# A change to a kernel

A Trainium2 kernel in raw Bass. Each change is traced through the code before it is run; then its result is given, and at the end why.

## The inputs

From the reference program:

~~~python
D_MODEL = 2048
BATCH = 1
SEQ = 256
DEPTH = 2
EPS = 1e-6
POOL_WINDOWS = (2, 4, 8, 16)
POOL_GROUPS = len(POOL_WINDOWS)
POOL_WIDTH = D_MODEL // 2
POOL_GC = POOL_WIDTH // POOL_GROUPS
DSA_HEADS = 16
DSA_HEAD_DIM = 64
DSA_WIDTH = DSA_HEADS * DSA_HEAD_DIM
IDX_HEADS = 16
IDX_DIM = 64
DSA_MAX_TOPK = 256
Q_BLOCK = 128
SWA_Q_HEADS = 32
SWA_KV_HEADS = 4
SWA_HEAD_DIM = 64
SWA_WIDTH = SWA_Q_HEADS * SWA_HEAD_DIM
WINDOW = 128
NUM_BUCKETS = 32
MAX_DISTANCE = 1024
BIAS_HEADS = 32
EVEN_SPLITS = (POOL_WIDTH, POOL_WIDTH,
               DSA_WIDTH, DSA_HEAD_DIM, DSA_HEAD_DIM,
               DSA_WIDTH,
               IDX_HEADS * IDX_DIM, IDX_DIM, IDX_HEADS)
EVEN_IN = sum(EVEN_SPLITS)
EVEN_OUT_IN = POOL_WIDTH + DSA_WIDTH
ODD_SPLITS = (SWA_WIDTH, SWA_KV_HEADS * SWA_HEAD_DIM, SWA_KV_HEADS * SWA_HEAD_DIM, SWA_WIDTH)
ODD_IN = sum(ODD_SPLITS)
DEPTH_2 = 1
N_HEADS = 8
HEAD_DIM = 128
ATTN_W = N_HEADS * HEAD_DIM
MOBA_BLOCK = 256
MOBA_TOPK = 3
LRU_CONV = 4
def setup_inputs(seed=0):
    out = dict(first_inputs(seed))
    for name, value in second_inputs(seed + 1).items():
        if name != "x":
            out[name + "_2"] = value
    return out
def setup_inputs(seed=0):
    import zlib
    import numpy as np
    out = dict(_drawn_inputs(seed))
    spreads = {}
    factors = {'even_norm': 2.721,
     'even_pool_scale': 5.976,
     'even_q_gain': 8.0,
     'even_k_gain': 8.0,
     'odd_norm': 8.0,
     'odd_q_gain': 8.0,
     'odd_k_gain': 8.0,
     'odd_sinks': 8.775,
     'norm_mix_g_2': 12.13,
     'gate_b_2': 30.915,
     'rel_table_2': 200.0,
     'lru_ba_2': 200.0,
     'lru_bx_2': 200.0,
     'norm_mlp_g_2': 110.139,
     'final_g_2': 21.78,
     'lru_conv_b_2': 64.0,
     'lru_lambda_2': 26.472,
     'w_attn_o_2': 7.786,
     'lru_conv_w_2': 8.0,
     'lru_wa_2': 8.0,
     'lru_wx_2': 8.0,
     'w_lru_o_2': 8.0}
    for name, (base, spread) in spreads.items():
        noise = np.random.default_rng([zlib.crc32(name.encode()), seed]).standard_normal(out[name].shape)
        drawn = base * np.exp(spread * noise) if base else spread * noise
        out[name] = jnp.asarray(drawn.astype(out[name].dtype))
    for name, factor in factors.items():
        out[name] = (out[name] * factor).astype(out[name].dtype)
    return out
~~~

## The kernel

This version passes the check below. Parts that the changes do not touch are left out, as marked.

~~~python
import math
from contextlib import ExitStack, contextmanager
import numpy as np
import concourse.bass as bass
from concourse import mybir
F32 = mybir.dt.float32
F32R = mybir.dt.float32r
ALU = mybir.AluOpType
ACT = mybir.ActivationFunctionType
AX_X = mybir.AxisListType.X
P = 128
T = 256
D = 2048
NT = D // P
HALF = NT // 2
# ... lines 16 to 18 left out
SUB = 1024
AHEAD = 4
RING = 8
# ... lines 22 to 49 left out
WIDE = 512
ROUNDS = D // WIDE
LAST_SUBS = 4
WARM = 18
SMALL = {}
# ... lines 55 to 61 left out
class Count:
    def __init__(self, sem):
        self.sem, self.base, self.i, self.step = sem, 0, None, 0
    @property
    def value(self):
        return self.base if self.i is None else self.i * self.step + self.base
    def add(self, n=1):
        self.base += n
        return self.value
@contextmanager
def loop(eng, n, steps):
    starts = [c.base for c, _ in steps]
# ... lines 74 to 77 left out
    for (c, step), start in zip(steps, starts):
        assert c.base == start + step, (c.sem, c.base - start, step)
        c.base, c.i = start + n * step, None
class Attention:
# ... lines 82 to 96 left out
    def n_flushes(self, u):
        return sum(last for *_, last in self.units[:u])
# ... lines 99 to 104 left out
    def place(self, u, kt):
        chunk, qt, _ = self.units[u]
# ... lines 107 to 113 left out
    def high_at(self, u):
        last = u == len(self.units) - 1
        return self.gate_at(u) + (0 if last or (self.heads, u) in ((SWA_HEADS, 5), (SWA_HEADS, 9)) else 1)
# ... lines 117 to 124 left out
BEFORE = {}
# ... lines 126 to 131 left out
def build(nc, x_in, w_in, small_in_dram, tables_in, onehot_in, const_in, final_in, gate_in, out):
    n_subs = w_in.shape[0]
# ... lines 134 to 140 left out
    def view(name, shape, offset, dt=F32):
        return nc.alloc_sbuf_tensor_at(name, shape, dt, offset=offset)
    with ExitStack() as ctx:
        def sem(name):
            return ctx.enter_context(nc.semaphore(name))
        X = fixed("X", [P, NT, T])
        ring_at = place[0]
        RAW = fixed("RAW", [P, RING, SUB])
        WL = view("WL", [P, RING, SUB], ring_at, F32R)
        WH = fixed("WH", [P, AHEAD, SUB], F32R)
# ... lines 151 to 154 left out
        G2 = fixed("G2", [P, NT, 2, T], F32R)
        GH, GL = G2[:, :, 0, :], G2[:, :, 1, :]
        s_at = place[0]
        S = fixed("S", [P, 8 * HALF, T])
        small = fixed("small", [P, N_SMALL])
        ident = fixed("ident", [P, P])
        ones = fixed("ones", [P, P])
# ... lines 162 to 177 left out
        q_var = fixed("q_var", [P, 2, 16])
        gg = fixed("gg", [P, 2])
        def unit(k):
            return s_at + 4 * UNIT * k
# ... lines 182 to 210 left out
        XC2 = view("XC2", [P, HALF, 2, T], gunit(2), F32R)
        XCH, XCL = XC2[:, :, 0, :], XC2[:, :, 1, :]
# ... lines 213 to 215 left out
        LRU_M = S[:, 24:32, :]
        XC = S[:, 56:64, :]
        SP8 = view("SP8", [P, 8, HALF], rq_at)
        MIX = view("MIX", [P, 2, D], s_at)
# ... lines 220 to 225 stand in the diff
        GAIN = view("GAIN", [P, D], s_at + 4 * 48 * T)
        Y = view("Y", [P, 2, D], s_at + 4 * 16 * T)
        SQ_OUT = view("SQ_OUT", [P, 2 * ROUNDS, WIDE], h_at)
        PART = view("PART", [P, 2, ROUNDS], s_at + 4 * 12 * T)
        LAST_RS = view("LAST_RS", [P, 2, 4], s_at + 4 * 13 * T)
# ... lines 231 to 238 left out
        def gate_sums(gate, n):
            if gate == 0:
                return LOG[:, n // 2, (n % 2) * T:(n % 2 + 1) * T]
            return OP[:, (n % 2) * T:(n % 2 + 1) * T] if n >= 2 else PT[:, 2 * n:2 * n + 2, :].rearrange("p b q -> p (b q)")
        def halves_of(block):
            return GP[:, block % 2].rearrange("p (n h) t -> p n h t", h=2)
        raw_full = [sem(f"raw_full{k}") for k in range(RING)]
        hi_ready, lo_ready, subs_used = sem("hi_ready"), sem("lo_ready"), sem("subs_used")
        highs_used = sem("highs_used")
        psum_free, lo_taken = sem("psum_free"), sem("lo_taken")
        consts_in = sem("consts_in")
        first_left = sem("first_left")
        gain_in, small_in, sq0_ready = sem("gain_in"), sem("small_in"), sem("sq0_ready")
        x_in_sem = [sem(f"x_in{k}") for k in range(4)]
        hh_ready, hl_ready = sem("hh_ready"), sem("hl_ready")
        gh_ready, gl_ready = sem("gh_ready"), sem("gl_ready")
        sq_ready, ssq_done = sem("sq_ready"), sem("ssq_done")
        var_ready, std_ready = sem("var_ready"), sem("std_ready")
        gate_ready = sem("gate_ready")
        dve_step, pool_step, act_step = sem("dve_step"), sem("pool_step"), sem("act_step")
        consts_set = sem("consts_set")
        rows_done, rows_copied, rows_stored = sem("rows_done"), sem("rows_copied"), sem("rows_stored")
        bias_in = [sem("bias_in0"), sem("bias_in1")]
        idx_ready, idx_free, relu_used = sem("idx_ready"), sem("idx_free"), sem("relu_used")
        score_ready, score_causal = sem("score_ready"), sem("score_causal")
        log_ready, log_free = sem("log_ready"), sem("log_free")
        max_ready, p_ready = sem("max_ready"), sem("p_ready")
# ... lines 266 to 271 stand in the diff
        gate_b_in = [sem(f"gate_b_in{k}") for k in range(3)]
        q2_squared, q2_summed, q2_taken = sem("q2_squared"), sem("q2_summed"), sem("q2_taken")
        silu1, silu2, kv_head_ready = sem("silu1"), sem("silu2"), sem("kv_head_ready")
        once = {n: sem(n) for n in (
# ... lines 276 to 283 left out
        def _(sp):
            for k in range(AHEAD):
                sp.dma_start(X[:, 4 * k:4 * k + 4, :], x_in[:, 4 * k:4 * k + 4, :]).then_inc(x_in_sem[k], 16)
                sp.dma_start(RAW[:, k, :], w_in[k]).then_inc(raw_full[k], 16)
            for k in range(AHEAD, RING):
                sp.dma_start(RAW[:, k, :], w_in[k]).then_inc(raw_full[k], 16)
            with sp.Fori(1, n_subs // RING) as i:
                for k in range(RING):
                    sp.wait_ge(subs_used, RING * i + (k + 1 - RING))
                    sp.dma_start(RAW[:, k, :], w_in[RING * i + k]).then_inc(raw_full[k], 16)
# ... lines 294 to 301 left out
        def _(pe):
            sub, blk = Count(subs_used), Count(psum_free)
            pt_free = [None]
            def three(o, wh, wl, r2, start, stop):
                pe.matmul(o, wh, r2[:, 0, :], start=start, stop=False, skip_group_check=True)
                high = pe.matmul(o, wh, r2[:, 1, :], start=False, stop=False, skip_group_check=True)
                return high, pe.matmul(o, wl, r2[:, 0, :], start=False, stop=stop, skip_group_check=True)
            def by_halves(o, w, r, start, stop):
                for m in range(2):
# ... lines 311 to 319 stand in the diff
                elif blk.base >= 2:
                    pe.wait_ge(psum_free, blk.value - 1)
                blk.add()
                return blk.base - 1
            def gemm(R2, nkt=NT, k0=0, ready=None, tiles=None, tick=None, after={}, order=range(NT)):
                ps = halves_of(open_block())
                for group in [(j,) for j in range(nkt // 4)] if ready or tiles is not None else [range(nkt // 4)]:
                    for i, j in enumerate(group):
                        if ready is not None:
                            done, before, step = ready
                            pe.wait_ge(done, before + step * (j + 1))
                        pe.wait_ge(hi_ready, sub.value + i + 1)
                        wh = WH[:, (sub.base + i) % AHEAD].rearrange("p (k n) -> p k n", k=4)
                        for k in range(4):
                            if tiles is not None:
                                pe.wait_ge(hl_ready, tiles + 4 * j + k + 1)
                            for n in range(2):
                                mm = pe.matmul(ps[:, n], wh[:, k, n * P:(n + 1) * P], R2[:, k0 + order[4 * j + k]],
                                               start=(j == 0 and k == 0), stop=False, skip_group_check=True)
                        mm.then_inc(highs_used, 1)
# ... lines 340 to 346 stand in the diff
                                               R2[:, k0 + order[4 * j + k], 0, :], start=False,
                                               stop=(4 * j + k == nkt - 1), skip_group_check=True)
                        mm.then_inc(subs_used, 1)
                        sub.add()
                        if j in after:
# ... lines 352 to 358 stand in the diff
                                     start=start, stop=stop, skip_group_check=True)
                def highs(slot, j, h, k):
# ... lines 361 to 368 stand in the diff
                for j in range(n - LAST_SUBS if last else n):
                    if first is not None:
                        pe.wait_ge(gl_ready, first + j)
                    pe.wait_ge(hi_ready, sub.value + 1)
                    for k in range(2):
                        if tiles is not None:
                            pe.wait_ge(hl_ready, tiles + 2 * j + k + 1)
# ... lines 376 to 382 stand in the diff
                    sub.add()
                    if j in after:
                        after[j]()
# ... lines 386 to 393 stand in the diff
                            if h:
                                mm.then_inc(subs_used, 1)
                        if h == 0:
                            mm.then_inc(half_done, 1)
            def gemm_two(R2, tiles, waits, tick):
                places, n = [], 0
                for b, group in ((0, (0, 1)), (1, (0, 1)), (0, (2,)), (1, (2,)), (0, (3,)), (1, (3,))):
# ... lines 401 to 403 left out
                    for i, j in enumerate(group):
                        if b == 0:
                            pe.wait_ge(gl_ready, waits[j])
                        pe.wait_ge(hi_ready, sub.value + i + 1)
                        wh = WH[:, (sub.base + i) % AHEAD].rearrange("p (k n) -> p k n", k=4)
                        for k in range(4):
                            for m in range(2):
                                mm = pe.matmul(ps[:, m], wh[:, k, m * P:(m + 1) * P], R2[:, tiles[4 * j + k]],
                                               start=(j == 0 and k == 0), stop=False, skip_group_check=True)
                        mm.then_inc(highs_used, 1)
# ... lines 414 to 420 stand in the diff
                                               R2[:, tiles[4 * j + k], 0, :], start=False,
                                               stop=(j == 3 and k == 3), skip_group_check=True)
                        mm.then_inc(subs_used, 1)
                        sub.add()
            def gemm_pair(R2, tiles, waits, tick):
                halves, n = [], 0
                for b, pairs in ((0, range(6)), (1, range(6)), (0, (6, 7)), (1, (6, 7))):
                    if pairs[0] == 0:
                        halves.append(GP[:, open_block() % 2])
                    for j in pairs:
                        if b == 0 and j % 2 == 0:
# ... lines 432 to 438 stand in the diff
                                c = slice(m * P, (m + 1) * P)
                                high, mm = three(halves[b][:, m], wh[:, k, c], wl[:, k, c], R2[:, kt],
                                                 start=(j == 0 and k == 0 and m % 2 == 0), stop=(j == 7 and k == 1))
                        high.then_inc(highs_used, 1)
                        mm.then_inc(subs_used, 1)
                        sub.add()
                        tick(n)
                        n += 1
            def gemms(n, R2):
                with loop(pe, n, [(sub, 4 * AHEAD), (blk, 4)]):
                    for _ in range(4):
                        gemm(R2)
            def ssq(n):
                pe.wait_ge(sq_ready, n + 1)
                for k in range(1 if n else 2):
                    mm = pe.matmul(OP[:, 0:T], ones[:, :], SQACC[:, k, :], start=(k == 0), stop=(n > 0 or k == 1))
# ... lines 455 to 463 left out
            def attend(a, tick, q_of, k_of, v_of):
                u0, bank0, pk0, f0, _ = BEFORE[a]
                L = LBUF[a]
                for u, d, flush in reversed(a.due(tick)):
                    chunk, qt, _ = a.units[u]
# ... lines 469 to 480 left out
                for u, d, flush in reversed(a.due(tick)):
                    chunk, qt, _ = a.units[u]
# ... lines 483 to 506 left out
                for u, d, _ in reversed(a.due(tick)):
# ... lines 508 to 519 left out
            for _ in range(WARM):
                pe.matmul(OP[:, 0:P], ones[:, :], ones[:, :], start=True, stop=True)
            gemm(H2, tiles=0)
# ... lines 523 to 539 left out
            def tick1(n):
# ... lines 541 to 547 left out
                if n == 7:
                    pe.wait_ge(once["ksq1"], 1)
                    pe.wait_ge(rows_copied, 1)
                    pe.matmul(LOG[:, 0, 0:T], ones[0:HD, :], KSQ1[0:HD, :], start=True, stop=True)\
# ... lines 552 to 568 left out
                       lambda h, kt: V1[:, kt, HD:2 * HD])
            for b in range(20):
                gemm(H2, tick=lambda j: tick1(4 * b + j))
            for half in range(2):
                ps = GP[:, open_block() % 2]
# ... lines 574 to 580 stand in the diff
                            c = slice(n * P, (n + 1) * P)
                            kt = 4 * half + 2 * g + k
                            high, mm = three(ps[:, 2 * g + n], wh[:, g, k, c], wl[:, g, k, c], G2[:, kt],
                                       start=(k == 0 and n == 0), stop=(k == 1))
                high.then_inc(highs_used, 1)
                mm.then_inc(subs_used, 1)
                sub.add()
                tick1(L1_POOL + half)
            gemm_two(G2, L1_OUT_TILES, (2, 4, 5, 6), lambda n: tick1(L1_POOL + 2 + n))
            for _ in range(2):
                gemm(G2, order=L1_OUT_TILES)
            gemms(1, G2)
            gemm(H2, tiles=16)
            ssq(1)
            gemm(H2)
            def tick2(n):
# ... lines 597 to 599 left out
                if n == 4:
                    pe.wait_ge(once["ksq2"], 1)
                    pe.wait_ge(log_free, BEFORE[SWA][1])
                    for a in range(2):
                        r = slice(HD * a, HD * a + HD)
                        mm = pe.matmul(LOG[r, 0, :].rearrange("p (a t) -> p a t", a=2), ones[r, 0:HD],
# ... lines 606 to 625 left out
            gemm_pair(G2, range(NT), (8, 10, 12, 14), lambda n: tick2(64 + n))
            gemms(1, G2)
            by_token(H2, tiles=32, after={3: lambda: ssq(2)})
            by_token(H2)
# ... lines 630 to 635 left out
            def lru_gates(half):
                if half == 0:
                    pe.wait_ge(once["xc_lo"], 1)
                    pe.wait_ge(log_free, BEFORE[MOBA][1] + MOBA.n_banks(4))
                    pe.wait_ge(*pt_free[0])
                else:
                    pe.wait_ge(once["lru_taken"], 1)
                slot, low = take_sub()
# ... lines 644 to 650 stand in the diff
                sub.add()
            for b in range(20):
                gemm(H2, tick=lambda j: tick3(4 * b + j))
                if 4 * b + 4 in (L3_GATES, L3_GATES + 8):
                    lru_gates((4 * b + 4 - L3_GATES) // 8)
            for B2, k0, ready in ((G2, 0, (gl_ready, 18)), (G2, HALF, (gl_ready, 19))):
                with loop(pe, 2, [(sub, 3 * RING), (blk, 4)]):
                    for _ in range(2):
                        by_token(H2)
                        pe.wait_ge(*ready)
                        by_token(B2, 4, k0)
# ... lines 662 to 664 left out
            for q in range(ROUNDS):
                by_token(H2, after={3 + 2 * h: lambda h=h: turn_mix(q - 1, h) for h in range(2)} if q else {})
                pe.wait_ge(once["sc_lo1"], 1)
                by_token(SC2, 4)
            gemm(G2, ready=(gl_ready, 19, 2), after={h: lambda h=h: turn_mix(3, h) for h in range(2)})
            for b in range(3):
                gemm(G2)
            gemms(1, G2)
            gemm(H2, tiles=48)
# ... lines 674 to 677 left out
            turn(0)
            for n in range(1, 8):
                gemm(H2)
                turn(n)
# ... lines 682 to 698 stand in the diff
                    if sub.i is not None or sub.base >= AHEAD:
# ... lines 700 to 705 stand in the diff
            def block_splits(tick=None, subs=4):
                if tick:
                    for j in range(2):
                        tick(j)
# ... lines 710 to 715 left out
            def leave_low(subs):
                act.wait_ge(subs_used, used.add(subs))
                if blk.base:
                    act.wait_ge(psum_free, blk.value)
                blk.add()
                act.activation(LO[:, :, :], halves_of(blk.base - 1)[:, :, 1, :], ACT.Copy).then_inc(lo_taken, 1)
# ... lines 722 to 730 left out
            def h_hi(gain, t0, n, ready):
                act.wait_ge(*ready)
                for k in range(n):
                    act.activation(HH[:, bass.ds(t0 + k, 1), :], X[:, bass.ds(t0 + k, 1), :], ACT.Copy,
                                   scale=small[:, bass.ds(t0 + (SMALL[gain] + k), 1)]).then_inc(hh_ready, 1)
            def two_residual_blocks(gain, tick):
                splits(8, tick)
                for t0, subs, more in ((0, 7, 1), (2, 1, 3)):
                    used.add(subs)
                    blk.add()
                    h_hi(gain, t0, 2, (psum_free, blk.value))
# ... lines 742 to 744 left out
                h_hi(gain, 4, 2, (psum_free, blk.value))
                for t0 in range(6, NT, 2):
                    wide_splits(4)
                    h_hi(gain, t0, 2, (psum_free, blk.value))
            def paired_residual_blocks(gain, tick):
                wide_splits(14, tick)
                first = (psum_free, blk.value)
                splits(1)
                h_hi(gain, 0, 4, first)
# ... lines 754 to 756 left out
                second = (psum_free, blk.value)
# ... lines 758 to 762 left out
                h_hi(gain, 8, 2, (psum_free, blk.value))
                for t0 in (10, 12, 14):
                    wide_splits(4)
                    h_hi(gain, t0, 2, (psum_free, blk.value))
            def mix_hi(q, h):
                act.wait_ge(mix_turned, 2 * q + h + 1)
                act.activation(GH[:, 4 * q:4 * q + 4, h * P:(h + 1) * P], PT[:, :, :], ACT.Copy).then_inc(gh_ready, 1)
            def residual_blocks(gain):
                for b in range(8):
                    wide_splits(4, lambda j: mix_hi(3, j) if b == 0 and j < 2 else None)
                    h_hi(gain, 2 * b, 2, (psum_free, blk.value))
            def attend(a, tick):
                u0, _, pk0, f0, v0 = BEFORE[a]
# ... lines 776 to 778 left out
                for u, d, flush, chunk, qt, fl in due:
                    if d == 3:
# ... lines 781 to 783 left out
                        if a is SWA:
# ... lines 785 to 790 left out
                for u, d, flush, chunk, qt, fl in due:
                    if d == 5:
                        nk, c = P * (qt + 1), 4 * (chunk % a.per)
                        act.wait_ge(sums_ready, u0 + u + 1)
                        for h in range(4):
                            ins = act.activation(L[:, u % 2, h, 0:nk], L[:, u % 2, h, 0:nk], ACT.Copy,
                                                 scale=r_sums[:, c + h:c + h + 1])
                        ins.then_inc(p_scaled, 1)
                for u, d, flush, chunk, qt, fl in due:
                    turned = d - a.turn_at(u)
                    if turned in range(len(a.packs(u))):
# ... lines 802 to 809 left out
                        act.activation(pts[:, place, :].rearrange("p (b q) -> p b q", b=4), PT[:, :, :],
                                       ACT.Copy).then_inc(pt_taken, 1)
                    if flush == 1:
# ... lines 813 to 815 left out
                        act.activation(TF[:, :], OP[:, :], ACT.Copy).then_inc(ot_taken, 1)
                for u, d, flush, chunk, qt, fl in due:
                    if flush == a.high_at(u):
                        t0 = 4 * (a.n_flushes(u) // 2) + (HALF if a is DSA else 0)
                        act.wait_ge(ot_taken if a is MOBA else gated, fl + 1)
                        act.activation(GH[:, t0:t0 + 4, qt * P:(qt + 1) * P],
                                       TF[:, :].rearrange("p (b q) -> p b q", b=4), ACT.Copy).then_inc(gh_ready, 1)
            act.dma_start(small[:, 0:NT], small_in_dram[:, 0:NT]).then_inc(gain_in, 16)
            act.wait_ge(consts_set, 1)
            act.activation(gg[:, 0:1], ones[:, 0:1], ACT.Copy).then_inc(act_step, 1)
# ... lines 826 to 841 left out
            def tick1(n):
# ... lines 843 to 859 left out
                if n in L1_SILU:
                    half = L1_SILU.index(n)
                    act.wait_ge(psum_free, 15 + 2 * half)
                    g = S[:, 16 + 4 * half:20 + 4 * half, :]
                    act.activation(g, g, ACT.Silu).then_inc(silu1, 1)
                if n == L1_POOL - 5:
                    act.wait_ge(once["pooled"], 1)
                    act.activation(GH[:, 0:8, :], S[:, 0:8, :], ACT.Copy).then_inc(once["pooled_hi"], 1)
                if n in (L1_POOL - 2, L1_POOL):
                    half = n // L1_POOL
                    act.wait_ge(psum_free, L1_PROJ - 2 + 2 * half)
                    g = S[:, 32 + 4 * half:36 + 4 * half, :]
# ... lines 872 to 874 left out
            for half in range(2):
                wide_splits(1, lambda j: tick1(L1_POOL + half))
                act.wait_ge(psum_free, blk.value)
                act.activation(GH[:, 4 * half:4 * half + 4, :], S[:, 24 + 4 * half:28 + 4 * half, :], ACT.Copy)\
# ... lines 879 to 883 left out
            def tick2(n):
# ... lines 885 to 901 left out
                if n in L2_ROOT:
                    root(q_var[:, 0, :], q_var[:, 1, :])
# ... lines 904 to 911 left out
            with loop(act, 2, rounds):
                for _ in range(4):
                    block_splits()
            def lru_sigmoids(gate, half):
                dst, b = ((LRU_M, "ba"), (LRU_I, "bx"))[gate]
                for n in range(4):
                    t = 4 * half + n
                    ins = act.activation(dst[:, t, :], gate_sums(gate, n), ACT.Sigmoid, bias=col(b, t))
                return ins
            def sc_hi(half):
                act.wait_ge(once[f"sc_ready{half}"], 1)
                t = slice(4 * half, 4 * half + 4)
                act.activation(SCH[:, t, :], S[:, 16 + 4 * half:20 + 4 * half, :], ACT.Copy)\
                   .then_inc(once[f"sc_hi{half}"], 1)
            def tick3(n):
                attend(MOBA, n)
                if n == L3_CONV + 16:
                    act.wait_ge(once["xc_ready"], 1)
                    act.activation(XCH[:, :, :], XC, ACT.Copy).then_inc(once["xc_hi"], 1)
                if n == L3_CONV + 17:
                    act.wait_ge(once["abs_lam"], 1)
                    act.activation(SP8[:, 1, :], SP8[:, 0, :], ACT.Exp, scale=-1.0).then_inc(once["exp_lam"], 1)
                if n == L3_GATES:
                    act.wait_ge(subs_used, lru_subs[0])
# ... lines 936 to 938 left out
                if n == L3_GATES + 8:
                    act.wait_ge(subs_used, lru_subs[1])
# ... lines 941 to 945 left out
                if n in (L3_LRU - 1, L3_LRU):
                    for t in range(4 * (n - L3_LRU + 1), 4 * (n - L3_LRU + 2)):
                        ins = act.activation(LRU_A[:, t, :], LRU_M[:, t, :], ACT.Exp, scale=SP8[:, 6, t:t + 1])
# ... lines 949 to 951 left out
                if n == L3_LRU + 1:
                    for t in range(HALF):
                        act.activation(LRU_M[:, t, :], LRU_M[:, t, :], ACT.Tanh, scale=SP8[:, 7, t:t + 1])
                if n == L3_LRU + 2:
                    act.activation(LRU_A2[:, :, :], LRU_A[:, :, :], ACT.Square).then_inc(once["a_squared"], 1)
                if n == L3_LRU + 4:
                    act.wait_ge(once["m2_ready"], 1)
                    act.activation(LRU_M, LRU_M, ACT.Sqrt, scale=2.0 ** 100).then_inc(once["mult_ready"], 1)
# ... lines 960 to 963 left out
                if n == L3_LRU + 17:
                    act.wait_ge(once["lru_ready"], 1)
                    act.activation(GH[:, 8:16, :], S[:, 32:40, :], ACT.Copy).then_inc(gh_ready, 1)
# ... lines 967 to 969 left out
            for b in range(20):
                block_splits(lambda j: tick3(4 * b + j))
                if 4 * b + 4 in (L3_GATES, L3_GATES + 8):
                    splits(1)
                    used.add(1)
                    lru_subs.append(sub.base - AHEAD)
            sc_hi(1)
            def gates():
                act.wait_ge(psum_free, blk.value)
                act.activation(SG[:, :, :], SG[:, :, :], ACT.Sigmoid).then_inc(gate_ready, 1)
            for branch in range(2):
                with loop(act, 2, [(sub, 24), (blk, 4), (used, 24)] + [(c, 16 * 3) for c in raw]):
                    for _ in range(2):
# ... lines 983 to 985 left out
            for q in range(ROUNDS):
# ... lines 987 to 990 left out
            def hidden_hi(t0):
                act.wait_ge(psum_free, blk.value)
                act.activation(GH[:, bass.ds(t0, 2), :], UT, ACT.Square)
                act.activation(UU, UT, ACT.Square).then_inc(gh_ready, 1)
            def take_turned(n):
                q, h = n // 2, n % 2
                act.wait_ge(xt_ready, n + 1)
                act.activation(XT[:, h, WIDE * q:WIDE * q + WIDE].rearrange("p (b t) -> p b t", b=4), PT[:, :, :],
                               ACT.Copy).then_inc(xt_taken, 1)
# ... lines 1000 to 1002 left out
            for g in range(4):
# ... lines 1004 to 1015 left out
                            block_splits()
                            hidden_hi(8 * i + 2 * b)
                if g < 3:
                    with loop(act, 2, [(sub, 16), (blk, 2), (used, 16)] + [(c, 16 * 2) for c in raw]):
# ... lines 1020 to 1026 stand in the diff
                    last_square(q, h)
                    if q == ROUNDS - 1:
                        root(LAST_RS[:, h, 0:1], LAST_RS[:, h, 1:2])
                        act.wait_ge(last_rs, h + 1)
                        c = slice(2 * WIDE, 3 * WIDE)
                        act.activation(Y[:, h, c], Y[:, h, c], ACT.Copy, scale=LAST_RS[:, h, 2:3])\
                           .then_inc(third_ready, 1)
        @block.vector
        def _(dve):
            sub, used, blk = Count(lo_ready), Count(subs_used), Count(psum_free)
            hh, gh, gr, steps_n = Count(hh_ready), Count(gh_ready), Count(gate_ready), Count(dve_step)
# ... lines 1038 to 1047 stand in the diff
                    if tick:
                        tick(j)
            def block_splits(tick):
                tick(0)
                tick(1)
# ... lines 1053 to 1059 left out
            def block_done(n):
                dve.wait_ge(subs_used, used.add(n))
                blk.add()
                return GP[:, (blk.base - 1) % 2]
            def whole(dst, n=4):
# ... lines 1065 to 1067 left out
                return dve.tensor_tensor(dst, halves_of(blk.base - 1)[:, :, 0, :], LO[:, :, :], ALU.add)
# ... lines 1069 to 1105 left out
            def add_residual(t0, subs=4):
                block_done(subs)
                ps, s = halves_of(blk.base - 1), bass.ds(t0, 2)
                step(dve.tensor_tensor(X[:, s, :], ps[:, :, 0, :], X[:, s, :], ALU.add))
                dve.tensor_tensor(X[:, s, :], ps[:, :, 1, :], X[:, s, :], ALU.add).then_inc(psum_free, 1)
            def add_tokens(q, half=None):
                ps = block_done(8).rearrange("p (h n) t -> p h (n t)", h=2)
                for h in range(2):
                    x = XT[:, h, bass.ds(WIDE * q, WIDE)]
                    ins = dve.tensor_tensor(x, ps[:, h], x, ALU.add)
                    if half is not None and h == 0:
                        ins.then_inc(half, 1)
# ... lines 1118 to 1163 left out
            def attend(a, tick, scale, gate=None, mask=None):
                u0, bank0, pk0, f0, _ = BEFORE[a]
# ... lines 1166 to 1169 left out
                for u, d, flush, chunk, qt, fl in due:
                    if flush == a.high_at(u) + 1:
                        t0 = 4 * (a.n_flushes(u) // 2) + (HALF if a is DSA else 0)
                        q = slice(qt * P, (qt + 1) * P)
                        g_lo(GL[:, t0:t0 + 4, q], tf, GH[:, t0:t0 + 4, q])
                for u, d, flush, chunk, qt, fl in due:
                    if d == 4:
                        c = slice(4 * (chunk % a.per), 4 * (chunk % a.per) + 4)
                        dve.wait_ge(p_ready, u0 + u + 1)
                        if a is SWA:
# ... lines 1180 to 1182 left out
                for u, d, flush, chunk, qt, fl in due:
                    if gate is not None and flush == a.gate_at(u):
                        g = a.n_flushes(u) // 2
                        dve.wait_ge(gate, g + 1)
# ... lines 1187 to 1189 left out
                for u, d, flush, chunk, qt, fl in due:
                    if d == 1:
# ... lines 1192 to 1197 left out
                        for heads in a.banks(u):
                            dve.wait_ge(log_ready, bank + 1)
                            for m, h in enumerate(heads):
                                ins = dve.scalar_tensor_tensor(
                                    out=L[:, u % 2, h, 0:nk], in0=LOG[:, bank % 2, m * nk:(m + 1) * nk],
                                    scalar=scale(4 * chunk + h, qt), in1=B[:, gc % 2, h, nk - 1::-1],
# ... lines 1204 to 1207 left out
                        if mask is not None:
# ... lines 1209 to 1212 left out
                        if a is SWA:
# ... lines 1214 to 1231 left out
            dve.tensor_tensor(gg[:, 0:1], col("dsa_q"), col("dsa_k"), ALU.mult)
            step(dve.tensor_tensor(gg[:, 1:2], col("swa_q"), col("swa_k"), ALU.mult))
# ... lines 1234 to 1253 left out
            def tick1(n):
# ... lines 1255 to 1264 left out
                if n == 8:
                    rsqrt(LOG[:, 0, 0:T], HD, TF[:, 0:T], TF[:, T:], RK1[:, :], (once["ksq1_summed"], 1))
                    for a in range(2):
                        ins = dve.scalar_tensor_tensor(out=KT1[HD * a:HD * a + HD, :], in0=EA[0:HD, :],
                                                       scalar=gg[0:HD, 0:1], in1=RK1[0:HD, :], op0=ALU.mult,
# ... lines 1270 to 1290 left out
                attend(DSA, n, lambda h, qt: rq[:, 16 * qt + h:16 * qt + h + 1], gate=silu1,
# ... lines 1292 to 1300 left out
            for half in range(2):
                ps = block_done(1)
                dve.wait_ge(once["silu_pool"], half + 1)
                for k in range(4):
                    t = 4 * half + k
# ... lines 1306 to 1308 left out
                splits(1, lambda j: tick1(L1_POOL + half))
                t = slice(4 * half, 4 * half + 4)
                g_lo(GL[:, t, :], S[:, 24 + 4 * half:28 + 4 * half, :], GH[:, t, :])
# ... lines 1312 to 1317 left out
            def tick2(n):
# ... lines 1319 to 1326 left out
                if n in L2_HEADS:
                    k = L2_HEADS.index(n)
                    r = slice(HD * (k % 2), HD * (k % 2) + HD)
                    for a in range(2):
                        step(dve.scalar_tensor_tensor(out=K2[HD * a:HD * a + HD, k, :], in0=KV2[r, k // 2, :],
                                                      scalar=gg[r, 1:2], in1=RK2[r, k // 2, :], op0=ALU.mult,
                                                      op1=ALU.mult))
                    dve.sem_inc(kv_head_ready, 1)
                if n in L2_VAR:
                    j = L2_VAR.index(n)
                    variance(PT[:, 0, 0:16], HD, q_var[:, 0, :], (q2_summed, j + 1))
                    dve.wait_ge(var_ready, std.base + 1)
                    dve.sem_inc(q2_taken, 1)
                attend(SWA, n, lambda h, qt: rq[:, 16 * (h // 8) + 8 * qt + h % 8:16 * (h // 8) + 8 * qt + h % 8 + 1],
                       gate=silu2)
                if n - 2 in L2_SUMS:
                    j = L2_SUMS.index(n - 2)
                    y = rq[:, 16 * j:16 * j + 16]
                    rsqrt_of(q_var[:, 0, :], q_var[:, 1, :], y)
# ... lines 1346 to 1371 left out
            def taps(dst, src, t, name, n, bias=None):
                w = col(name, HALF * (n - 1) + t)
                if bias is None:
# ... lines 1375 to 1386 left out
            def sc_product(half):
                sb, conv = S[:, 16 + 4 * half:20 + 4 * half, :], S[:, 48 + 4 * half:52 + 4 * half, :]
                dve.wait_ge(psum_free, L3_BLOCKS - 2 + 2 * half)
                dve.tensor_tensor(sb, sb, conv, ALU.mult)\
                   .then_inc(once[f"sc_ready{half}"], 1)
            def sc_lo(half):
                dve.wait_ge(once[f"sc_hi{half}"], 1)
                t = slice(4 * half, 4 * half + 4)
                dve.tensor_tensor(SCL[:, t, :], S[:, 16 + 4 * half:20 + 4 * half, :], SCH[:, t, :].bitcast(F32),
                                  ALU.subtract).then_inc(once[f"sc_lo{half}"], 1)
# ... lines 1397 to 1465 left out
            def mix_block(branch, q, tick=None):
# ... lines 1467 to 1476 left out
                for h in range(2):
# ... lines 1478 to 1481 left out
                    if branch:
                        if h:
                            dve.wait_ge(psum_free, blk.value)
# ... lines 1485 to 1489 left out
            for branch in range(2):
                dve.wait_ge(gate_b_in[branch], 16)
                with loop(dve, 2, [(sub, 24), (used, 24), (blk, 4), (gr, 2)] + [(steps_n, 2)] * branch) as i:
# ... lines 1493 to 1495 left out
            for q in range(ROUNDS):
# ... lines 1497 to 1503 left out
            for g in range(4):
# ... lines 1505 to 1516 left out
                if g == 0:
                    dve.wait_ge(xt_taken, 2 * ROUNDS)
                if g < 3:
                    with loop(dve, 2, [(sub, 16), (used, 16), (blk, 2)]) as i:
# ... lines 1521 to 1527 left out
            def last_norm(h):
                c = slice(3 * WIDE, 4 * WIDE)
                dve.wait_ge(*((psum_free, blk.value + 1) if h else (half_added, ROUNDS)))
                step(dve.tensor_tensor(Y[:, h, c], XT[:, h, c], GAIN[:, c], ALU.mult))
                dve.wait_ge(last_squares, 2 * ROUNDS - 1 + h)
                n = LAST_RS[:, h]
                step(dve.tensor_reduce(n[:, 3:4], PART[:, h, :], AX_X, ALU.add))
                dve.tensor_scalar(n[:, 0:1], n[:, 3:4], 1.0 / D, EPS, ALU.mult, ALU.add).then_inc(var_ready, 1)
                rsqrt_of(n[:, 0:1], n[:, 1:2], n[:, 2:3])
                dve.sem_inc(last_rs, 1)
                dve.tensor_scalar(Y[:, h, 0:2 * WIDE], Y[:, h, 0:2 * WIDE], n[:, 2:3], None, ALU.mult)\
                   .then_inc(out_ready, 1)
# ... lines 1540 to 1550 stand in the diff
                dve.wait_ge(*((subs_used, used.value + 8) if h else (half_done, 1)))
                x = XT[:, h, 3 * WIDE:]
                dve.tensor_tensor(x, GP[:, blk.base % 2, 2 * h:2 * h + 2, :].rearrange("p n t -> p (n t)"), x, ALU.add)\
                   .then_inc(psum_free if h else half_added, 1)
                last_norm(h)
        @block.gpsimd
        def _(pool):
# ... lines 1558 to 1585 left out
            step(pool.memset(ones[:, :], 1.0))
# ... lines 1587 to 1598 left out
            pool.affine_select(out=s, in_=s, compare_op=ALU.is_ge, fill=FUTURE, base=0,
# ... lines 1600 to 1620 left out
            squares(2, lambda j: (psum_free, L2_BLOCKS - (5, 4, 2, 0)[j]))
            load_biases(MOBA, (0, 1))
            for k, done in enumerate(((once["lru_ready"], 1), (once["lru_ready"], 1), (gl_ready, 19))):
                pool.wait_ge(*done)
                pool.dma_start(GATE_B[k][:, :], gate_in[k:k + 1, :].to_broadcast([P, D])).then_inc(gate_b_in[k], 16)
# ... lines 1626 to 1631 stand in the diff
                  / np.float32(math.log(max_distance / 16)) * np.float32(16)).astype(np.int32)
    return np.where(n < 16, n, np.minimum(large, 31))
def shape_constants():
    onehot = np.zeros((33, 3, ROWS), np.float32)
# ... lines 1636 to 1648 left out
def blocks(w, cols, wide=256, tiles=range(NT)):
    w = w[:, cols]
    k, n = w.shape
    w = w.reshape(k // P, P, n)[list(tiles)[:k // P]]
    per = SUB // wide
    w = w.reshape(k // (per * P), per, P, n // wide, wide).transpose(3, 0, 2, 1, 4)
    return w.reshape(-1, P, SUB)
# ... lines 1656 to 1660 left out
def weight_stream(a):
# ... lines 1662 to 1665 left out
    subs = [keys.reshape(4, 4, P, 256).transpose(0, 2, 1, 3).reshape(4, P, SUB)]
    subs += [blocks(w, r(at, 1024)) for at in (4224, 2048, 0, 3200, 1024)]
    pw = f["even_pool_w"].reshape(2, 2, 2, P, 256)
    subs += [pw.transpose(0, 3, 1, 2, 4).reshape(2, P, SUB),
# ... lines 1670 to 1681 left out
    for k, n in enumerate(("w_attn_o_2", "w_lru_o_2", "w_sc_o_2")):
        gates = blocks(w, r(8192 + D * k, D), WIDE).reshape(4, 8, P, SUB)
        outs = blocks(f[n], r(0, D), WIDE).reshape(4, 4, P, SUB)
        subs += [np.concatenate([gates, outs], axis=1).reshape(-1, P, SUB)]
    subs += [blocks(f["w_out_2"], r(0, D))]
    up = blocks(f["w_mlp_up_2"], r(0, 4 * D)).reshape(4, 32, P, SUB)
# ... lines 1688 to 1690 left out
def tiles(v):
    return np.asarray(v, np.float32).reshape(-1, P).T
def kernel(**a):
# ... lines 1694 to 1697 left out
    small = np.concatenate(
        [tiles(a[n][0]) for n in ("even_norm", "odd_norm", "norm_mix_g_2", "norm_mlp_g_2")]
        + [tiles(a["even_pool_scale"][0])]
        + [twice(a[n][0]) for n in ("even_q_gain", "even_k_gain", "odd_q_gain", "odd_k_gain")]
        + [tiles(v) for v in a["lru_conv_w_2"][0]]
        + [tiles(a[n][0]) for n in ("lru_conv_b_2", "lru_ba_2", "lru_bx_2", "lru_lambda_2")]
        + [tiles(v) for v in a["sc_conv_w_2"][0]]
# ... lines 1705 to 1721 left out
~~~

## The check

Each version is built for the chip and then run in the instruction-level simulator with its race detector on. The run must end, and the outputs must be finite and agree with the reference within bounds. A version can fail by a data race, a semaphore race, a deadlock, NaN or inf, wrong values, a read of memory that it has not written, or a refusal by the build. The simulator fills memory that was never written with NaN and refuses most reads of bytes that still belong to an earlier tile.

## Change 1, to the kernel above

~~~diff
--- before.py
+++ after.py
@@ -220,6 +220,7 @@
         SG = view("SG", [P, 2, WIDE], s_at + 4 * 16 * T)
         YT = view("YT", [P, 2, WIDE], s_at + 4 * 20 * T)
         GATE_B = [view(f"GATE_B{k}", [P, D], s_at + 4 * t * T) for k, t in enumerate((24, 56, 32))]
+        NEG_HIGH = view("NEG_HIGH", [P, 2, SUB], s_at + 4 * 56 * T, F32R)
         UT = S[:, 0:2, :]
         UU = S[:, 4:6, :]
         XT = view("XT", [P, 2, D], s_at + 4 * 32 * T)
@@ -266,6 +267,7 @@
         pt_ready, pt_taken, pv_done = sem("pt_ready"), sem("pt_taken"), sem("pv_done")
         sums_ready, p_scaled, ot_taken, gated = sem("sums_ready"), sem("p_scaled"), sem("ot_taken"), sem("gated")
         out_ready, out_done, last_squares = sem("out_ready"), sem("out_done"), sem("last_squares")
+        neg_ready, low_summed = sem("neg_ready"), [sem("low_summed0"), sem("low_summed1")]
         xt_ready, xt_taken, gain_last, last_rs = sem("xt_ready"), sem("xt_taken"), sem("gain_last"), sem("last_rs")
         half_done, half_added, third_ready = sem("half_done"), sem("half_added"), sem("third_ready")
         mix_ready, mix_turned = sem("mix_ready"), sem("mix_turned")
@@ -311,9 +313,13 @@
                     c = slice(HD * m, HD * m + HD)
                     mm = pe.matmul(o[c], w[:, c], r, start=start, stop=stop, skip_group_check=True)
                 return mm
-            def take_sub():
+            def take_sub(j=0, summed=None):
                 pe.wait_ge(lo_ready, sub.value + 1)
-                return sub.base % AHEAD, sub.base % RING
+                if summed is not None and j % 2:
+                    n = (summed + j) // 2
+                    pe.wait_ge(low_summed[n % 2], 16 * (n // 2 + 1))
+                    return sub.base % AHEAD, NEG_HIGH[:, n % 2]
+                return sub.base % AHEAD, WL[:, sub.base % RING]
             def open_block():
                 if blk.base == 2 and blk.i is None:
                     pe.wait_ge(first_left, 1)
@@ -340,7 +346,7 @@
                         if tick and j % 2:
                             tick(j // 2)
                     for j in group:
-                        wl = WL[:, take_sub()[1]].rearrange("p (k n) -> p k n", k=4)
+                        wl = take_sub()[1].rearrange("p (k n) -> p k n", k=4)
                         for k in range(4):
                             for n in range(2):
                                 mm = pe.matmul(ps[:, n, 1, :], wl[:, k, n * P:(n + 1) * P],
@@ -352,7 +358,7 @@
                             after[j]()
                         if tick and j % 2:
                             tick(2 + j // 2)
-            def by_token(R2=G2, n=8, k0=0, first=None, tiles=None, after={}, last=False):
+            def by_token(R2=G2, n=8, k0=0, first=None, tiles=None, after={}, last=False, summed=None):
                 ps = GP[:, open_block() % 2].rearrange("p (h n) t -> p h (n t)", h=2)
                 def held(part, h, w, j, k, start=False, stop=False):
                     return pe.matmul(ps[:, h], R2[:, k0 + 2 * j + k, part, h * P:(h + 1) * P], w[:, k],
@@ -361,8 +367,8 @@
                     w = WH[:, slot].rearrange("p (k n) -> p k n", k=2)
                     held(0, h, w, j, k, start=(j == 0 and k == 0))
                     return held(1, h, w, j, k)
-                def lows(slot, j, h):
-                    w = WL[:, slot].rearrange("p (k n) -> p k n", k=2)
+                def lows(low, j, h):
+                    w = low.rearrange("p (k n) -> p k n", k=2)
                     for k in range(2):
                         mm = held(0, h, w, j, k, stop=(j == n - 1 and k == 1))
                     return mm
@@ -376,7 +382,7 @@
                         for h in range(2):
                             mm = highs(sub.base % AHEAD, j, h, k)
                     mm.then_inc(highs_used, 1)
-                    _, low = take_sub()
+                    _, low = take_sub(j, summed)
                     for h in range(2):
                         mm = lows(low, j, h)
                     mm.then_inc(subs_used, 1)
@@ -386,8 +392,12 @@
                 if last:
                     for h in range(2):
                         for i in range(LAST_SUBS):
-                            j, slot, low = n - LAST_SUBS + i, (sub.base + i) % AHEAD, (sub.base + i) % RING
+                            j, slot, low = n - LAST_SUBS + i, (sub.base + i) % AHEAD, WL[:, (sub.base + i) % RING]
                             pe.wait_ge(lo_ready, sub.value + i + 1)
+                            if summed is not None and j % 2:
+                                m = (summed + j) // 2
+                                pe.wait_ge(low_summed[m % 2], 16 * (m // 2 + 1))
+                                low = NEG_HIGH[:, m % 2]
                             for k in range(2):
                                 highs(slot, j, h, k)
                             mm = lows(low, j, h)
@@ -414,7 +424,7 @@
                         tick(n)
                         n += 1
                     for j in group:
-                        wl = WL[:, take_sub()[1]].rearrange("p (k n) -> p k n", k=4)
+                        wl = take_sub()[1].rearrange("p (k n) -> p k n", k=4)
                         for k in range(4):
                             for m in range(2):
                                 mm = pe.matmul(ps[:, m, 1, :], wl[:, k, m * P:(m + 1) * P],
@@ -432,7 +442,7 @@
                             pe.wait_ge(gl_ready, waits[j // 2])
                         slot, low = take_sub()
                         wh = WH[:, slot].rearrange("p (k n) -> p k n", k=2)
-                        wl = WL[:, low].rearrange("p (k n) -> p k n", k=2)
+                        wl = low.rearrange("p (k n) -> p k n", k=2)
                         for k in range(2):
                             kt = tiles[2 * j + k]
                             for m in range(4):
@@ -574,7 +584,7 @@
                 pe.wait_ge(once["pooled_lo"], 1)
                 slot, low = take_sub()
                 wh = WH[:, slot].rearrange("p (g k n) -> p g k n", g=2, k=2)
-                wl = WL[:, low].rearrange("p (g k n) -> p g k n", g=2, k=2)
+                wl = low.rearrange("p (g k n) -> p g k n", g=2, k=2)
                 for g in range(2):
                     for k in range(2):
                         for n in range(2):
@@ -644,7 +654,7 @@
                 for gate in range(2):
                     for n in range(4):
                         c = slice((4 * gate + n) * P, (4 * gate + n + 1) * P)
-                        high, mm = three(gate_sums(gate, n), WH[:, slot, c], WL[:, low, c], XC2[:, 4 * half + n],
+                        high, mm = three(gate_sums(gate, n), WH[:, slot, c], low[:, c], XC2[:, 4 * half + n],
                                    start=(n % 2 == 0), stop=True)
                 high.then_inc(highs_used, 1)
                 mm.then_inc(subs_used, 1)
@@ -682,17 +692,16 @@
             for g in range(4):
                 if g:
                     gemms(2, H2)
-                by_token(first=28 + 8 * g)
-                by_token()
-                by_token()
-                by_token(last=(g == 3))
+                by_token(first=28 + 8 * g, summed=(0 if g == 3 else None))
+                for q in range(1, 4):
+                    by_token(last=(g == 3 and q == 3), summed=(8 * q if g == 3 else None))
         @block.scalar
         def _(act):
             sub, blk = Count(hi_ready), Count(psum_free)
             raw = [Count(raw_full[k]) for k in range(RING)]
             var, used = Count(var_ready), Count(subs_used)
             rounds = [(sub, 16), (blk, 4), (used, 16)] + [(c, 16 * 2) for c in raw]
-            def splits(n, tick=None):
+            def splits(n, tick=None, summed=None):
                 for j in range(n):
                     slot, full = sub.base % AHEAD, sub.base % RING
                     act.wait_ge(raw_full[full], raw[full].add(16))
@@ -700,6 +709,12 @@
                         act.wait_ge(highs_used, sub.value - (AHEAD - 1))
                         act.wait_ge(lo_ready, sub.value - (AHEAD - 1))
                     act.activation(WH[:, slot], RAW[:, full], ACT.Copy).then_inc(hi_ready, 1)
+                    if summed is not None and j % 2:
+                        m = (summed + j) // 2
+                        if m >= 2:
+                            act.wait_ge(subs_used, sub.value - 3)
+                        act.activation(NEG_HIGH[:, m % 2], RAW[:, full], ACT.Copy, scale=-1.0)\
+                           .then_inc(neg_ready, 1)
                     sub.add()
                     if tick:
                         tick(j)
@@ -1020,7 +1035,7 @@
                         for _ in range(2):
                             wide_splits(8)
             for q in range(ROUNDS):
-                splits(min(8, n_subs - sub.base))
+                splits(min(8, n_subs - sub.base), summed=8 * q)
                 blk.add()
                 for h in range(2):
                     act.wait_ge(*((psum_free, blk.value) if h else (half_added, q + 1)))
@@ -1038,10 +1053,14 @@
             std, lo = Count(std_ready), Count(lo_taken)
             adds = [(sub, 16), (used, 16), (blk, 4), (steps_n, 4)]
             rounds = adds + [(lo, 4)]
-            def splits(n, tick=None):
+            def splits(n, tick=None, summed=None):
                 for j in range(n):
                     low = sub.base % RING
                     dve.wait_ge(hi_ready, sub.value + 1)
+                    if summed is not None and j % 2:
+                        dve.tensor_copy(gg[:, 0:1], ones[:, 0:1]).then_inc(lo_ready, 1)
+                        sub.add()
+                        continue
                     dve.tensor_tensor(WL[:, low], RAW[:, low], WH[:, sub.base % AHEAD].bitcast(F32), ALU.subtract)\
                        .then_inc(lo_ready, 1)
                     sub.add()
@@ -1540,11 +1559,11 @@
                 c = slice(3 * WIDE, 4 * WIDE)
                 dve.tensor_scalar(Y[:, h, c], Y[:, h, c], n[:, 2:3], None, ALU.mult).then_inc(out_ready, 1)
             for q in range(ROUNDS - 1):
-                splits(min(8, n_subs - sub.base))
+                splits(min(8, n_subs - sub.base), summed=8 * q)
                 add_tokens(q, half_added)
                 if q:
                     last_gain(q - 1)
-            splits(n_subs - sub.base)
+            splits(n_subs - sub.base, summed=8 * (ROUNDS - 1))
             dve.wait_ge(psum_free, blk.value)
             step(last_gain(ROUNDS - 2))
             for h in range(2):
@@ -1626,6 +1645,10 @@
             squares(3, lambda j: (psum_free, MIX_BLOCKS + 2 + 2 * j))
             pool.wait_ge(psum_free, OUT_BLOCKS)
             pool.dma_start(GAIN[:, :], final_in.to_broadcast([P, D])).then_inc(gain_last, 16)
+            for m in range(16):
+                pool.wait_ge(neg_ready, m + 1)
+                pool.dma_start(NEG_HIGH[:, m % 2, :], w_in[n_subs - 31 + 2 * m], accum_op=ALU.add)\
+                    .then_inc(low_summed[m % 2], 16)
 def buckets(max_distance):
     n = np.arange(T)
     large = 16 + (np.log(np.maximum(n, 1).astype(np.float32) / np.float32(16))
~~~

### Trace

1. The hunks, in order.
 - `NEG_HIGH`: a new F32R view [P, 2, 1024] at `s_at + 4 * 56 * T`, 8 KiB per partition, two slots.
 - New semaphores `neg_ready`, `low_summed0` and `low_summed1`.
 - `take_sub(j, summed)`: returns an AP instead of an index; for odd j it waits on `low_summed` and returns `NEG_HIGH[:, n % 2]`.
 - `gemm`, `gemm_two`, `gemm_pair`, the pool projection and `lru_gates`: adapted to the AP return.
 - `by_token`: gains `summed`, used in the normal path and in the `last` path.
 - The final `by_token` calls: `summed = 8 * q` when g == 3.
 - ScalarE `splits`: for odd j writes `NEG_HIGH` as minus the high part and increments `neg_ready`.
 - VectorE `splits`: for odd j replaces the subtraction with a one-column copy into `gg`.
 - Final loops of both engines: pass `summed=8 * q`.
 - GpSimd: 16 accumulating DMAs of `w_in[n_subs - 31 + 2 * m]` into `NEG_HIGH[:, m % 2]`.

2. Space. `S` has 8 * HALF = 64 tiles of 1 KiB. `Y` holds tiles 16..31, `XT` 32..47, `GAIN` 48..55 and `NEG_HIGH` 56..63. `PART` and `LAST_RS` are at 12 and 13. `GATE_B[1]` and `XC` share tiles 56..63, but belong to the mixer, and the MLP output has begun long after. No new allocation is made. In the printed lines nothing else lives there in the final rounds.

3. AP refactor. The old `WL[:, take_sub()[1]]` becomes `take_sub()[1]`, with `WL[:, sub.base % RING]` returned when `summed` is None. The LRU site goes from `WL[:, low, c]` to `low[:, c]`. `lows` rearranges `low` directly. These are the same bytes, so this closes.

4. The operands. ScalarE writes `ACT.Copy, scale=-1.0` into F32R SBUF, which negates the value written to `WH`. The DMA adds an F32 source to an F32R destination. The Trainium skill on DMA says that accumulation and casts belong to the GpSimd queue, and that a float32r destination always casts. The issuing queue is `pool`, so the engine is right. Whether the rounding falls before or after the add is not stated by the skill.

5. Pool's rows. Let S0 = n_subs - 32, the first sub of the last four `by_token` calls, since each uses n = 8. m = 0 loads S0 + 1, m = 2 loads S0 + 5 and m = 15 loads S0 + 31. On TensorE, q = 0 and j = 1 gives n = 0, j = 5 gives n = 2, and q = 3, j = 7 gives 15. Pool and TensorE agree. Slots alternate, and each slot has its own semaphore at 16 per DMA, so a wait of `16 * (n // 2 + 1)` counts only that slot.

6. ScalarE's j is a count inside `splits`, not a sub number. Does its j = 0 at q = 0 name sub S0? The printed code says how `sub` relates to the subs used. In layer 3, after `splits(1)` and `used.add(1)`, it runs `lru_subs.append(sub.base - AHEAD)`, and later `act.wait_ge(subs_used, lru_subs[0])` before handling the gate sums. For that wait to cover the gates' own sub, `sub.base` must be 4 above the gates' count.

 With U subs used through the block, ScalarE has split U + 4, then U + 5 after `splits(1)`. U + 5 - 4 = U + 1 is exactly the count including the gates sub. So ScalarE runs a constant AHEAD = 4 subs ahead of the TensorE block.

7. Does the lead reach the final loop? The loops between advance `sub` and `used` equally: `(sub, 24)` with `(used, 24)`, then `(sub, 16)` with `(used, 16)`. TensorE uses the same number: 8 + 4 per mixer call, 32 per `by_token` group. Lines 983 to 1015 are partly left out.

 The final line supports it: `splits(min(8, n_subs - sub.base))`. With a start at S0 the remainders would be 32, 24, 16 and 8, and `min` would never act. With a start at S0 + 4 they are 28, 20, 12 and 4, and the last round splits 4. The order also fits: after `splits(8)` ScalarE waits on `half_added` at q + 1, the end of the TensorE block, so without a lead the next block could not start splitting before that. VectorE's `splits(n_subs - sub.base)` has the same shape.

8. First trips with the lead. ScalarE at q = 0 has subs S0..S0+3 already split, by calls that carried no `summed`. Its j = 1 is sub S0 + 5.
 - TensorE at S0 + 1 issues highs, increments `highs_used`, then waits for `low_summed[0] >= 16`.
 - ScalarE at S0 + 5 needs `highs_used >= S0 + 2`, which those highs give. It writes minus the high of S0 + 5 into slot 0, as m = 0.
 - Pool adds `w_in[S0 + 1]`. Slot 0 now holds a difference of two unrelated subs, finite but wrong. TensorE goes on with it.
 - TensorE at S0 + 3 issues highs and waits for `low_summed[1] >= 16`. ScalarE at S0 + 7 needs `highs_used >= S0 + 4`, which is met; m = 1 is written and summed. TensorE goes on.

9. The next trip, m = 2. TensorE at S0 + 5 (j = 5) issues highs, then waits for `low_summed[0] >= 32`, in `pe.wait_ge(low_summed[n % 2], 16 * (n // 2 + 1))` with n = 2. That needs Pool's third DMA, which waits for `neg_ready >= 3`.

 ScalarE's third increment is at its j = 5, sub S0 + 9. There m >= 2, so it first runs `act.wait_ge(subs_used, sub.value - 3)`, which is `subs_used >= S0 + 6`. That value is reached only when TensorE finishes the lows of S0 + 5, the sub on which it is waiting. TensorE waits on Pool, Pool on ScalarE, and ScalarE on TensorE. No other instruction increments these semaphores, so the cycle holds on every schedule.

10. Is the same wait sound without the lead? At sub s the slot's earlier user is s - 4, and `subs_used >= s - 3` covers it; for s = S0 + 5 it asks for S0 + 2, already used. So the slot arithmetic is right for a start at S0, and the fault is the label j being shifted by 4. Even without that wait, the `summed` splits under the lead number 8 + 8 + 8 + 4 = 28, which gives 14 increments of `neg_ready` against Pool's 16.

11. VectorE. The `gg` copy waits for `hi_ready` and increments `lo_ready`. `gg` is last used for the key scalings in layer 2 among printed lines, and `ones` is constant. Two `gg` copies have an even sub's `tensor_tensor` between them, unless a round boundary adds more; both are writes by one engine, and nothing reads the result. No value depends on it.

12. RAW and WL. They share `ring_at`; on odd subs with `summed`, VectorE leaves `WL` unwritten, so ScalarE's second read of RAW meets no writer. With the lead, VectorE's labels would shift similarly, and parity stays equal since 4 is even. SP's reload waits on `subs_used`. No race appears before the cycle closes.

13. Ranking. The wrong sums at m = 0 are met earlier in time but reach no output, because the run stops at S0 + 5. The hang is certain once ScalarE starts the final loop 4 subs ahead, which `sub.base - AHEAD` and `min(8, n_subs - sub.base)` both show. The remaining doubt is the left-out lines between, which could drop the lead, and the F32R accumulate at build. The forecast is a deadlock among TensorE, GpSimd and ScalarE in the last four blocks.

Verdict before the run: it deadlocks (chance of passing: 12 in 100).

### Result

The version failed with a data race.

~~~text
RaceCondition: Single-core race (core 0)
WRITE(gg_74) without proper synchronization with prior op WRITE(gg_74) which is DVE instruction #1724, but this WRITE is only synchronized with DVE instructions through #1721.
Prior Instruction I-21055 : DVE TensorCopy wait:S[hi_ready]>=758 out=[dt.float32@gg_74_set:[[2, 128], [1, 1]]] in=[dt.float32@ones_58_set:[[128, 128], [1, 1]]]  update:S[lo_ready]++1
Current Instruction I-21059 : DVE TensorCopy wait:S[hi_ready]>=760 out=[dt.float32@gg_74_set:[[2, 128], [1, 1]]] in=[dt.float32@ones_58_set:[[128, 128], [1, 1]]]  update:S[lo_ready]++1
~~~

## Trying a fix

DVE #1724, the `gg` copy waiting for `hi_ready` 758, is followed by another at 760. ScalarE's corresponding `lo_ready` wait is for `sub.value - (AHEAD - 1)`, 756, which omits the prior copy's increment, number 758. An even-sub subtraction between them is no completion wait. The added `tensor_copy` line is at fault; it must wait for all earlier `lo_ready` increments. This placeholder occurs at one printed place only. Step 9 already found the cycle hidden behind this race: `summed` on the splitters starts at S0 + 4, but on TensorE and Pool at S0. Subs S0 + 1 and S0 + 3 are likely split inside a left-out loop, so they keep `WL`; TensorE's labels must shift by AHEAD, and Pool must make 14 sums beginning at `n_subs - 27`.

~~~diff
--- before.py
+++ after.py
@@ -316,5 +316,5 @@
             def take_sub(j=0, summed=None):
                 pe.wait_ge(lo_ready, sub.value + 1)
-                if summed is not None and j % 2:
+                if summed is not None and summed + j > 0 and j % 2:
                     n = (summed + j) // 2
                     pe.wait_ge(low_summed[n % 2], 16 * (n // 2 + 1))
@@ -693,7 +693,7 @@
                 if g:
                     gemms(2, H2)
-                by_token(first=28 + 8 * g, summed=(0 if g == 3 else None))
+                by_token(first=28 + 8 * g, summed=(-AHEAD if g == 3 else None))
                 for q in range(1, 4):
-                    by_token(last=(g == 3 and q == 3), summed=(8 * q if g == 3 else None))
+                    by_token(last=(g == 3 and q == 3), summed=(8 * q - AHEAD if g == 3 else None))
         @block.scalar
         def _(act):
@@ -1059,4 +1059,5 @@
                     dve.wait_ge(hi_ready, sub.value + 1)
                     if summed is not None and j % 2:
+                        dve.wait_ge(lo_ready, sub.value)
                         dve.tensor_copy(gg[:, 0:1], ones[:, 0:1]).then_inc(lo_ready, 1)
                         sub.add()
@@ -1646,7 +1647,7 @@
             pool.wait_ge(psum_free, OUT_BLOCKS)
             pool.dma_start(GAIN[:, :], final_in.to_broadcast([P, D])).then_inc(gain_last, 16)
-            for m in range(16):
+            for m in range(14):
                 pool.wait_ge(neg_ready, m + 1)
-                pool.dma_start(NEG_HIGH[:, m % 2, :], w_in[n_subs - 31 + 2 * m], accum_op=ALU.add)\
+                pool.dma_start(NEG_HIGH[:, m % 2, :], w_in[n_subs - 27 + 2 * m], accum_op=ALU.add)\
                     .then_inc(low_summed[m % 2], 16)
 def buckets(max_distance):
~~~

The wait counts the earlier `gg` copy, so the two writes are ordered, and it needs only earlier VectorE increments. Splits of 8, 8, 8 and 4 give 14 negated parts, matching Pool; m = 0 is S0 + 5 and m = 13 is S0 + 31 everywhere. For m = 2 ScalarE needs S0 + 5 used, which m = 0 now permits. Risks are left-out users of tiles 56 to 63 and the rounding of the F32R accumulation; neither seems likely enough to outweigh this. Chance of passing: 74 in 100.

The patched version passed the check.

The run confirms that the waits and the shifted labels pass together; neither was tested alone, and the patched version was not run on a chip. The patch orders the two `gg` copies, which changes no printed value and so only meets the checker's rule, and it breaks the cycle of step 9, which would hang a chip too. Its wait for `sub.value` also covers the even sub's subtraction just before, more than the two copies need. It gives up negated parts for S0 + 1 and S0 + 3; placing their splits in a left-out loop was a guess, marked as likely.

## Why change 1 failed

The message carries the deciding rule: issue order on VectorE alone does not order two writes of the same bytes. Before the change each split wrote `WL[:, low]`, a slot that returns after 8 subs, while the order through ScalarE already reached 4 back; the dummy's column returns after 2. For this pair only the checker objects: both copies write 1.0 from `ones`, and no printed later line reads the column.

The trace in hindsight. Step 11 went wrong. It closed the `gg` copies with "both are writes by one engine, and nothing reads the result", assuming that one engine's queue orders its writes and that unread bytes cannot race. Applying the `lo_ready` wait to subs s and s - 2 would have shown the gap: it covers only s - 4 and earlier. The even sub's `tensor_tensor` in between does not help: the high part of sub s - 1 that it waits for covers only s - 5 and earlier. Step 12's closing line, "No race appears before the cycle closes", is false for the same reason, and so the verdict named the deadlock instead of the race.

The lead of four in steps 6 and 7 is supported by the pass with Pool starting at `n_subs - 27`. The cycle of step 9 stands by the code, though the failing run stopped before it: ScalarE meets its blocking wait at S0 + 9, while the second copy, for S0 + 7, needs no third sum. In the patched version S0 + 5 waits for 16, fed by its own sum, and Pool issues 14 sums, the number that step 10 counted on ScalarE.

To carry over. When a dummy instruction is added only to carry a semaphore increment, check its repeated destination as a write-after-write: find the wait that covers the previous copy, and count how many trips back it reaches.
